# A change to a kernel

A Trainium2 kernel in raw Bass. Each change is traced through the code before it is run; then its result is given, and at the end why.

## The inputs

From the reference program:

~~~python
D_MODEL = 1024
BATCH = 1
SEQ = 256
DEPTH = 2
DEC_BATCH = 1
DEC_SEQ = 1024
PAST_LEN = 256
GRID_W = 64
EPS = 1e-6
ADA_CHUNKS = 6
DN_HEADS = 4
DN_DK = 128
DN_DV = 128
DN_CONV = 3
DN_CHUNK = 64
QK_WIDTH = DN_HEADS * DN_DK
V_WIDTH = DN_HEADS * DN_DV
POOL_WINDOWS = (2, 4, 8, 16)
POOL_GROUPS = 4
POOL_WIDTH = D_MODEL // 2
POOL_GW = POOL_WIDTH // POOL_GROUPS
OFF_Z = 2 * QK_WIDTH + V_WIDTH
OFF_AB = OFF_Z + V_WIDTH
OFF_POOL = OFF_AB + 4 * DN_HEADS
MIX0_IN = OFF_POOL + POOL_WIDTH
HY_WIDTH = D_MODEL
HY_ORDER = 2
HY_SHORT = 3
HY_EMB = 33
HY_BANDS = (HY_EMB - 1) // 2
HY_FFN = 64
HY_MAX_DECAY = math.log(1e-2) / 0.3
HY_MIN_DECAY = math.log(1e-2) / 1.5
FFN_HIDDEN = 2816
FFN_CONV = 3
kernel_name = 'hybrid_deltanet_pool_hyena_diffusion_step'
~~~

The reference program's inputs, by name, type and shape:

~~~text
x_prompt: float32 [1, 256, 1024]
x_sample: float32 [1, 1024, 1024]
state_l0_fwd: float32 [1, 4, 128, 128]
state_l0_bwd: float32 [1, 4, 128, 128]
c: float32 [1, 1024]
c_ctx: float32 [1024]
l0_ada_w: float32 [1024, 6144]
l0_ada_b: float32 [6144]
l0_norm1: float32 [1024]
l0_w_in: float32 [1024, 2576]
l0_dn_conv_w: float32 [3, 1536]
l0_dn_a_log: float32 [2, 4]
l0_dn_dt_bias: float32 [2, 4]
l0_dn_norm_w: float32 [128]
l0_pool_w: float32 [4, 128, 128]
l0_pool_scale: float32 [512]
l0_w_out: float32 [1024, 1024]
l0_norm2: float32 [1024]
l0_ffn_up: float32 [1024, 5632]
l0_ffn_conv_w: float32 [3, 3, 2816]
l0_ffn_conv_b: float32 [2816]
l0_ffn_down: float32 [2816, 1024]
l1_ada_w: float32 [1024, 6144]
l1_ada_b: float32 [6144]
l1_norm1: float32 [1024]
l1_w_in: float32 [1024, 3072]
l1_hy_short_w: float32 [3, 3072]
l1_hy_short_b: float32 [3072]
l1_hy_w1: float32 [33, 64]
l1_hy_b1: float32 [64]
l1_hy_w2: float32 [64, 64]
l1_hy_b2: float32 [64]
l1_hy_w3: float32 [64, 64]
l1_hy_b3: float32 [64]
l1_hy_w4: float32 [64, 4096]
l1_hy_freq: float32 [64]
l1_hy_bias: float32 [2, 1024]
l1_w_out: float32 [1024, 1024]
l1_norm2: float32 [1024]
l1_ffn_up: float32 [1024, 5632]
l1_ffn_conv_w: float32 [3, 3, 2816]
l1_ffn_conv_b: float32 [2816]
l1_ffn_down: float32 [2816, 1024]
final_norm: float32 [1024]
~~~

## The kernel

This version passes the check below. Parts that the changes do not touch are left out, as marked.

~~~python
import math
from contextlib import ExitStack
import concourse.bass as bass
import numpy as np
from concourse import mybir
F32 = mybir.dt.float32
F32R = mybir.dt.float32r
ALU = mybir.AluOpType
ACT = mybir.ActivationFunctionType
AX = mybir.AxisListType
P = 128
D = 1024
KD = D // P
NS, NP_ = 1024, 256
N = NS + NP_
# ... lines 16 to 21 left out
HEADS = 4
GRID_W = 64
ROWS = NS // GRID_W
# ... lines 25 to 34 left out
NCH = D // HC
# ... lines 36 to 65 left out
        for a, n, _ in GROUPS:
# ... lines 67 to 81 left out
    lo, hi = math.log(1e-2) / 1.5, math.log(1e-2) / 0.3
# ... lines 83 to 117 left out
    def __init__(self, sem, names, rounds=1, before=0):
        self.sem, self.names, self.rounds, self.before = sem, list(names), rounds, before
# ... lines 120 to 122 left out
    def at(self, step, round_=0):
        return self.before + round_ * len(self.names) + self.index[step] + 1
    def end(self):
        return self.before + self.rounds * len(self.names)
    def did(self, step, round_=0):
        self.made += 1
        assert self.before + self.made == self.at(step, round_), (self.names, step, round_, self.made)
        return self.sem, 1
def build(nc, A, OUT):
    with ExitStack() as ctx:
        def sem(name):
            return ctx.enter_context(nc.semaphore(name))
        pieces = []
        PS = ctx.enter_context(nc.psum_tensor("PS", [P, 8, 512], F32))
        PSF = PS[:, :, :].rearrange("p b n -> p (b n)")
        class Region:
            def __init__(self, a, b):
                self.a, self.b = a, b
            def take(self, *shape, dtype=F32):
                n = math.prod(shape)
                self.a = -(-self.a // 8) * 8
                assert self.a + n <= self.b, (self.a, n, self.b)
                pieces.append(nc.alloc_sbuf_tensor_at(f"piece{len(pieces)}", [P, n], dtype, offset=BASE + 4 * self.a))
                v = pieces[-1][:, :]
                self.a += n
                if len(shape) == 2:
                    v = v.rearrange("p (a b) -> p a b", b=shape[1])
                if len(shape) == 3:
                    v = v.rearrange("p (a b c) -> p a b c", b=shape[1], c=shape[2])
                return v
            def half(self, *shape):
                v = self.take(*shape, dtype=F32R)
                return v, v.bitcast(F32)
        XT_AT, HT_AT = 0, KD * N
        FIX_AT = HT_AT + 2 * KD * NH
        W_AT = FIX_AT + 1400
# ... lines 159 to 161 left out
        HH, HH32, HL = HHW[:, :, 0:N], HHW32[:, :, 0:N], HLW[:, :, 0:N]
        fix = Region(FIX_AT, W_AT)
        VC = fix.take(VTILES * P)
        ident = fix.take(P)
# ... lines 166 to 173 left out
        def psum(bank, n):
            return PSF[:, bank * 512:bank * 512 + n]
# ... lines 176 to 190 left out
            def at(self, k):
                return self.sem, self.before + 16 * k
        def ended(eng, *which):
            for s in which:
                eng.wait_ge(s.sem, s.end())
# ... lines 196 to 212 left out
        def _(sp):
            for dst, k in ((ident, 0), (ones, 1)):
                sp.dma_start(dst, A["k_squares"][:, k * P:(k + 1) * P]).then_inc(s_const, 16)
            for j, name in enumerate(("c", "c_ctx")):
                src = A[name].rearrange("a b -> (a b)") if name == "c" else A[name]
                sp.dma_start(CR[:, j, :], src.rearrange("(p k) -> p k", p=P)).then_inc(s_cond, 16)
            sp.wait_ge(ve0.sem, ve0.at("zero_rows"))
            for name, rows in VECTORS:
                src = A[name]
                src = src if len(src.shape) == 1 else (src.rearrange("a b -> (a b)") if len(src.shape) == 2 else src.rearrange("a b c -> (a b c)"))
                width = min(P, src.shape[0])
                src = src.rearrange("(r c) -> r c", c=width)
                at, done = VCOL[name], 0
# ... lines 226 to 259 left out
        def load_x(r, slots, pairs):
            XR = [r.take(D) for _ in range(slots)]
            SQX = [r.take(D) for _ in range(2)]
            s_x = [sem(f"x_landed{slots}_{i}") for i in range(slots)]
# ... lines 264 to 268 left out
            def fetch(eng, t):
                if t >= slots:
                    eng.wait_ge(pe.sem, pe.at("hi", t - slots))
                    eng.wait_ge(ac.sem, ac.at("square", t - slots))
                src = A["x_sample"][0, t * P:(t + 1) * P, :] if t < NS // P else A["x_prompt"][0, t * P - NS:(t + 1) * P - NS, :]
                eng.dma_start(XR[t % slots], src).then_inc(s_x[t % slots], 16)
            def turn(eng, t):
                eng.wait_ge(s_x[t % slots], 16 * (t // slots + 1))
                for half, who in ((0, ve), (1, ac)):
                    if t >= len(pairs):
                        eng.wait_ge(who.sem, who.at(("lo", "hi")[half], t - len(pairs)))
                    for k in range(4):
                        kk = 4 * half + k
                        m = eng.transpose(PS[:, bank(t) + half, k * P:(k + 1) * P], XR[t % slots][:, kk * P:(kk + 1) * P], ident)
                    m.then_inc(*pe.did(("lo", "hi")[half], t))
            def low_channels(eng, t):
                eng.wait_ge(pe.sem, pe.at("lo", t))
                eng.tensor_copy(XT[:, 0:4, t * P:(t + 1) * P], PS[:, bank(t), :].rearrange("p (k t) -> p k t", t=P)).then_inc(*ve.did("lo", t))
# ... lines 287 to 293 left out
                eng.wait_ge(pe.sem, pe.at("hi", t))
# ... lines 295 to 303 left out
        NA, LANES = 4, 4
# ... lines 305 to 310 left out
        def _(sp):
            for n in range(NA):
                for t in ((0, 1, 2), (3, 4, 5), (6, 7), (8, 9))[n]:
                    x_fetch(sp, t)
                src = A["l0_ada_w"].rearrange("(p k) n -> p k n", k=KD)[:, :, n * 512:(n + 1) * 512]
# ... lines 316 to 321 left out
        def _(pe):
            pe.wait_ge(ve00.sem, ve00.at("wide"))
            def rows(n):
                pe.wait_ge(s_aw[n % RAWS], 16 * (n // RAWS + 1))
                if n >= 2:
                    pe.wait_ge(veR.sem, veR.at("rows", n - 2))
# ... lines 328 to 332 left out
                pe.wait_ge(veR.sem, veR.at("rows", n))
# ... lines 334 to 346 left out
        def _(ve):
            def rows(n):
                ve.wait_ge(peA.sem, peA.at("rows", n))
                if n >= 2:
                    ve.wait_ge(peT0.sem, peT0.at("turn", n - 2))
                ve.tensor_copy(AR[n % 2], PS[:, 2 + n % 2, :]).then_inc(*veR.did("rows", n))
# ... lines 353 to 365 left out
        prev = [pe0, ve0, ve00, ac0, peA, peT0, veR, veM] + x_steps
        LO_ON_VE = (2, 5, 7)
        W_FREE = (W_AT, W_AT + 3 * N)
        def norm(prev, x_ready, squares, which, shift, early, order=range(KD)):
# ... lines 370 to 422 left out
            def _(eng):
# ... lines 424 to 428 left out
                for k in range(KD + 1):
# ... lines 430 to 435 left out
                    if k - 1 in LO_ON_VE:
                        eng.wait_ge(ac3.sem, ac3.at(f"p{k - 1}"))
                        for (a, n, j), g in zip(GROUPS, "sp"):
                            eng.scalar_tensor_tensor(HL[:, k - 1, a:a + n], T[(k - 1) % 4][:, a:a + n], shift(k - 1, j), HH32[:, k - 1, a:a + n],
                                                     ALU.add, ALU.subtract).then_inc(*ve2.did(f"lo_{g}{k - 1}"))
            @program("po")
            def _(eng):
# ... lines 443 to 448 left out
                for k in po_tiles:
                    eng.wait_ge(ac3.sem, ac3.at(f"hi{k}"))
                    eng.tensor_tensor(HL[:, k, :], T[k % 4], HH32[:, k, :], ALU.subtract).then_inc(*po.did(f"lo{k}"))
            return [pe, poS, ac, ac2, ac3, ve, ve2, po], wait_lo
        def first_norm(prev, shift, early):
# ... lines 454 to 476 left out
            def _(eng):
                ended(eng, *prev)
                eng.activation(SS, SS, ACT.Sqrt, scale=1.0 / D, bias=eps).then_inc(*ac2.did("root"))
                early["ac"](eng)
                for k in range(KD):
                    eng.wait_ge(ve2.sem, ve2.at(f"p{k}"))
                    for (a, n, j), g in zip(GROUPS, "sp"):
                        dst = (HH[:, k] if k in LO_ON_VE else T[k % 4])[:, a:a + n]
                        eng.activation(dst, T[k % 4][:, a:a + n], ACT.Identity, bias=shift(k, j)).then_inc(*ac3.did(f"{g}{k}"))
                    if k not in LO_ON_VE:
                        eng.wait_ge(ac3.sem, ac3.at(f"p{k}"))
                        eng.activation(HH[:, k, :], T[k % 4], ACT.Copy).then_inc(*ac3.did(f"hi{k}"))
            @program("ve")
            def _(eng):
                eng.wait_ge(ac2.sem, ac2.at("root"))
                ended(eng, *prev)
                eng.reciprocal(SS, SS).then_inc(*ve.did("inv"))
                eng.wait_ge(ve.sem, ve.at("inv"))
                eng.tensor_tensor(DIAG, over(ident, NT), bcast(SS, P), ALU.mult).then_inc(*ve.did("diag"))
                eng.wait_ge(pe.sem, pe.end())
                for k in range(KD + 1):
# ... lines 498 to 503 left out
                    if k - 1 in LO_ON_VE:
                        eng.wait_ge(ac3.sem, ac3.at(f"p{k - 1}"))
                        for (a, n, j), g in zip(GROUPS, "sp"):
                            eng.scalar_tensor_tensor(HL[:, k - 1, a:a + n], T[(k - 1) % 4][:, a:a + n], shift(k - 1, j), HH32[:, k - 1, a:a + n],
                                                     ALU.add, ALU.subtract).then_inc(*ve2.did(f"lo_{g}{k - 1}"))
            @program("po")
            def _(eng):
                early["po"](eng)
                for k in po_tiles:
                    eng.wait_ge(ac3.sem, ac3.at(f"hi{k}"))
# ... lines 514 to 526 stand in the diff
                pe = steps("pe_w", ["used"], count)
                ac = steps("ac_w", ["hi"], count)
                po = steps("po_w", ["lo"], count)
                def load(self, eng, i, src, shape):
# ... lines 531 to 537 stand in the diff
                    if i >= count:
                        return
# ... lines 540 to 556 stand in the diff
            xh, xl = halves_of
            for n_, (w, x) in enumerate(((wh, xh), (wh, xl), (wl, xh))):
                for b, (a, n) in enumerate(chunks):
                    m = eng.matmul(PS[:, bank + b, 0:n], w, x[:, a:a + n], start=first and n_ == 0, stop=last and n_ == 2)
            return m
        def mod(layer, part):
            return lambda k, j: MOD[:, layer, 8 * part + k, j:j + 1]
        def mixer_even(before_norm, prev, h_ready, early):
            x_r = Region(XT_AT, HT_AT)
            PO, KT = x_r.take(HEADS, N), x_r.take(HEADS, N)
            r = Region(W_AT, ARENA - 256)
            QT, VT = r.take(HEADS, N), r.take(HEADS, N)
            late_at = r.a
            late = Region(r.a, r.a + 8712)
            ring_at = Region(r.a, r.a + 6144)
            r.a += 6144
            PADN = N + 4
            PAD, CV = r.take(PADN), r.take(PADN)
# ... lines 575 to 579 left out
            OT = Region(XT_AT, HT_AT).take(HEADS, N)
            top = Region(W_AT, W_AT + 2 * HEADS * N)
            GAP = 8
            WU = GAP + NS + GAP + NP_ + GAP
            UPAD, PA, PB, INV = top.take(WU), top.take(WU), top.take(WU), top.take(N)
# ... lines 585 to 588 left out
            w_in = A["l0_w_in"].rearrange("(k p) n -> p k n", p=P)
# ... lines 590 to 597 left out
            ring = weight_ring(ring_at, n_t)
            NB, PER, ADA_TILES = 2 * (13 - NA), 3, 7
            BW = [Region(W_AT + 5248 + 2048 * i, W_AT + 5248 + 2048 * (i + 1)).take(KD, 256) for i in range(2)]
            BR = [Region(W_AT + 9344 + 256 * i, W_AT + 9344 + 256 * (i + 1)).take(256) for i in range(2)]
# ... lines 602 to 606 left out
            def fetch_half(eng, h):
                if h >= 2:
                    eng.wait_ge(peB.sem, peB.at("rows", h - 2))
                layer, m = divmod(NA + h // 2, 12)
                at = m * 512 + h % 2 * 256
                eng.dma_start(BW[h % 2], A[f"l{layer}_ada_w"].rearrange("(p k) n -> p k n", k=KD)[:, :, at:at + 256]).then_inc(s_aw[h % 2], 16)
            def half_rows(eng, h):
                eng.wait_ge(s_aw[h % 2], 16 * (h // 2 + 2))
                if h >= 2:
                    eng.wait_ge(acBr.sem, acBr.at("rows", h - 2))
# ... lines 617 to 619 left out
                m.then_inc(*peB.did("rows", h))
            def half_columns(eng, h):
                eng.wait_ge(acBr.sem, acBr.at("rows", h))
# ... lines 623 to 625 left out
                m.then_inc(*peBt.did("turn", h))
            def half_leaves(eng, h):
                eng.wait_ge(peB.sem, peB.at("rows", h))
                if h >= 2:
                    eng.wait_ge(peBt.sem, peBt.at("turn", h - 2))
                eng.activation(BR[h % 2], PS[:, 6 + h % 2, 0:256], ACT.Copy).then_inc(*acBr.did("rows", h))
            def modulation(eng):
# ... lines 633 to 641 left out
                for i in range(1, 2):
                    layer, second = divmod(i, 2)
# ... lines 644 to 646 left out
                for i in range(1, 2):
                    layer, second = divmod(i, 2)
# ... lines 649 to 780 left out
            def _(eng):
                for i, (kind, g, _) in enumerate(tiles):
# ... lines 783 to 814 left out
                    for a, n, j in GROUPS:
                        src = PSF[:, 1536 * (i % 2) + a:1536 * (i % 2) + a + n]
# ... lines 817 to 842 left out
            def _(eng):
# ... lines 844 to 846 left out
                for g, w in enumerate(WINDOWS):
                    eng.wait_ge(ac.sem, ac.at("p", g))
                    src = UPAD
                    for i in range(doubled[g]):
# ... lines 851 to 857 left out
                        src = dst
# ... lines 859 to 871 left out
                for i in range(12):
# ... lines 873 to 884 left out
                    for k in range(3):
                        wcol = vec("l0_dn_conv_w", 12 * k + pos[kind] + g)
                        src, dst = PAD[:, k:k + PADN - 2], CV[:, 1:PADN - 1]
# ... lines 888 to 907 left out
                eng.tensor_scalar(BT, BT, 1.0, None, ALU.add).then_inc(*veG.did("one"))
                eng.wait_ge(veG.sem, veG.at("one"))
# ... lines 910 to 916 left out
                eng.tensor_tensor(HL[:, 4 + g, :], PO[:, g, :], HH32[:, 4 + g, :], ALU.subtract).then_inc(*poP.did("lo", g))
# ... lines 918 to 949 left out
            def chunk(it, d):
                first, count = (0, NS // P) if it < NS // P else (NS // P, NP_ // P)
# ... lines 952 to 1055 left out
            def _(eng):
                ended(eng, *part1, *part2)
                eng.wait_ge(s_small, 64)
                for stage, d, it in SCHEDULE:
                    pe, ve, ac, po, bf, cc, c = pe_d[d], ve_d[d], ac_d[d], po_d[d], B[d], C[d], chunk(it, d)
                    v = int(stage[1:]) if stage[1:].isdigit() else 0
                    def tt(step, out, a, b, op):
# ... lines 1063 to 1215 left out
            def _(eng):
                ended(eng, *part3)
                def out_step(i, k, first, last):
                    eng.wait_ge(*((poH.sem, poH.at("lo", k)) if k < HEADS else (poP.sem, poP.at("lo", k - 4))))
# ... lines 1220 to 1238 left out
                first, last = HEADS, HEADS - 1
# ... lines 1240 to 1266 left out
            def _(eng):
# ... lines 1268 to 1276 left out
                for i in range(HEADS):
                    eng.wait_ge(veH.sem, veH.at(f"mul{i}2"))
                    eng.activation(HH[:, i, :], OT[:, i, :], ACT.Copy).then_inc(*acHi.did("hi", i))
# ... lines 1280 to 1282 left out
            def _(eng):
                ended(eng, *part3)
                eng.wait_ge(s_zb, 32)
                for i in range(HEADS):
                    eng.wait_ge(acH.sem, acH.at("sq", i))
                    eng.scalar_tensor_tensor(OT[:, i, :], OT[:, i, :], vec("l0_dn_norm_w"), ZT[:, i, :], ALU.mult, ALU.mult).then_inc(*veH.did(f"gate{i}"))
# ... lines 1289 to 1291 left out
                def diagonal(i):
                    if i >= 2:
                        eng.wait_ge(peHb.sem, peHb.at("b", 3 * (i - 2) + 2))
                    eng.tensor_tensor(DIAG[i % 2], over(ident, NT), bcast(SS[:, NT * i:NT * (i + 1)], P), ALU.mult).then_inc(*veH.did(f"diag{i}"))
# ... lines 1296 to 1309 left out
                for i, m in enumerate(OUT_ORDER):
# ... lines 1311 to 1313 left out
                    for a, n, j in GROUPS:
                        at = 1536 * (i % 2) + a
                        eng.scalar_tensor_tensor(XT[:, m, a:a + n], PSF[:, at:at + n], MOD[:, 0, 16 + m, j:j + 1],
# ... lines 1317 to 1319 left out
            def _(eng):
                ended(eng, *part3)
                ring_out.lo(eng, 1)
                for i in range(HEADS):
                    eng.wait_ge(acHi.sem, acHi.at("hi", i))
                    eng.tensor_tensor(HL[:, i, :], OT[:, i, :], HH32[:, i, :], ALU.subtract).then_inc(*poH.did("lo", i))
                for i in range(2, KD):
                    ring_out.lo(eng, i)
            part4 = [peH, peHb, acH, acHr, acHi, veH, poH]
# ... lines 1329 to 1355 stand in the diff
                    m.then_inc(*ring.pe.did("used", i))
# ... lines 1357 to 1367 stand in the diff
                ended(eng, *prev)
                eng.wait_ge(*x_back)
                for i in range(KD):
                    eng.wait_ge(ring.pe.sem, ring.pe.at("used", i))
                    for a, n, j in GROUPS:
                        at = 1536 * (i % 2) + a
                        eng.scalar_tensor_tensor(XT[:, i, a:a + n], PSF[:, at:at + n], MOD[:, layer, 16 + i, j:j + 1],
# ... lines 1375 to 1378 left out
            return x_ready, range(KD), w_free, [ring.pe, ring.ac, ring.po, ve], out_rows, ring, ve
# ... lines 1380 to 1382 left out
        def conv_glu(layer, x_in, order, w_free, prev, out_rows, ring_before, x_steps, tail=None):
            order = list(order)
            r = Region(W_AT, ARENA)
# ... lines 1386 to 1391 left out
            sq_r = Region(squares_at, r.a)
            SQ = [sq_r.take(N), sq_r.take(N)]
            DIAG = Region(squares_at + N, squares_at + 2 * N).take(NT, P)
            CV, RS = r.take(N), r.take(N)
            GRID = (ROWS + 2) * (GRID_W + 2)
            PAD = r.take(GRID + NP_ + 2)
            if layer == 0:
                QW = r.take(KD, P)
                assert r.a <= W_AT + LATE + OUT_EVEN + 1024
            r.a = W_AT + LATE + OUT_EVEN + 1024
            HI1, LO1, RAW = r.half(1024), r.half(1024), r.take(1024)
            HI0, LO0 = r.half(1024), r.half(1024)
            SSQ, BA, BG = r.take(NT), r.take(2), r.take(2)
            SQ.append(Region(HT_AT + (KD - EARLY_U) * NH, HT_AT + (KD - EARLY_U + 1) * NH).take(N))
            inner = PAD[:, 0:GRID].rearrange("p (r c) -> p r c", c=GRID_W + 2)[:, 1:ROWS + 1, 1:GRID_W + 1]
            line = PAD[:, GRID + 1:GRID + 1 + NP_]
# ... lines 1408 to 1431 left out
            veU = steps("ve_norm_u", [f"c{q}" for q in range(KD)] + [f"d{q}" for q in range(KD)] + sum([[f"s{q}", f"p{q}"] for q in range(KD)], []))
# ... lines 1433 to 1527 left out
            def shape(item):
# ... lines 1529 to 1532 left out
            def _(eng):
                ended(eng, *w_free)
                for i, (kind, j, m) in enumerate(items):
                    if kind == "d":
                        a, b = GROUPS_OF[j][0] * P, (GROUPS_OF[j][-1] + 1) * P
                        src = down[a:b, m * 2 * P:(m + 1) * 2 * P].rearrange("(k p) n -> p k n", p=P)
                    else:
                        c = (HIDDEN if kind == "g" else 0) + j * P
                        src = upv[:, :, c:c + P]
# ... lines 1542 to 1545 left out
                            eng.wait_ge(peQ.sem, peQ.at("rows", q - 1))
# ... lines 1547 to 1550 left out
            def turn(eng, q):
                eng.wait_ge(acQ.sem, acQ.at("rows", q))
                at_ = P + 2 * (q // 2)
                eng.matmul(PS[:, 6 + q % 2, at_:at_ + 2], QR[q % 2], SEL, start=True, stop=True).then_inc(*peQt.did("turn", q))
# ... lines 1555 to 1594 left out
                        eng.wait_ge(po.sem, po.at("lo", tiles[-1]))
# ... lines 1596 to 1615 left out
                        eng.wait_ge(peQ.sem, peQ.at("rows", q))
                        if q >= 2:
                            eng.wait_ge(peQt.sem, peQt.at("turn", q - 2))
# ... lines 1619 to 1646 left out
                        eng.wait_ge(ac.sem, ac.at("hi", j))
                        (_, hh), (hl, _) = HIDS[j % SLOTS]
                        eng.tensor_tensor(hl, CV, hh, ALU.subtract).then_inc(*po.did("lo", j))
            @program("ve")
            def _(eng):
                ended(eng, *prev)
                eng.memset(PAD, 0.0).then_inc(*veZ.did("pad"))
                for i, (kind, j, mp) in enumerate(items):
# ... lines 1655 to 1669 left out
                    if kind == "a":
# ... lines 1671 to 1675 left out
                            eng.wait_ge(po.sem, po.at("lo", j - 1))
# ... lines 1677 to 1679 left out
                        for k in range(9):
                            w = vec(w_name, k * KH + j)
                            src = grid[:, k // 3:k // 3 + ROWS, k % 3:k % 3 + GRID_W]
# ... lines 1683 to 1687 left out
                        for k in range(3):
                            w = vec(w_name, (3 + k) * KH + j)
                            src, dst = PAD[:, GRID + k:GRID + k + NP_], CV[:, NS:N]
# ... lines 1691 to 1721 left out
        JOBS = [(c, order) for c in range(NCH) for order in range(2)]
# ... lines 1723 to 1749 left out
        N_TREE = 20
# ... lines 1751 to 1760 left out
        N_FOLD = 14
# ... lines 1762 to 1813 left out
        def mixer_hyena(before_norm, prev, h_ready, early):
# ... lines 1815 to 1825 left out
            HD = r.take(NPOS)
            PADN = N + 4
            ring_from = r.a
            ring_at, r.a = Region(r.a, r.a + 5 * 1024), r.a + 5 * 1024
            PAD, CV = r.take(PADN), [r.take(PADN) for _ in range(2)]
            STG = r.take(NT, P)
            m_r = Region(XT_AT, HT_AT)
            FEAT, ARG, TMP, RED, MLPW = m_r.take(NPOS), m_r.take(512), m_r.take(512), [m_r.take(512) for _ in range(2)], m_r.take(3, FFN64)
            n_t, nj = 6 * NCH, len(JOBS)
# ... lines 1835 to 1837 left out
            filt_dram = {"s": nc.dram_tensor("filters_s", (len(JOBS), P, 17, HC), F32, kind="Internal").ap(),
                         "p": nc.dram_tensor("filters_p", (len(JOBS), P, 5, HC), F32, kind="Internal").ap()}
            s_x, s_mlp, s_k, s_c = sem("x_spilled"), sem("mlp_landed"), sem("hyena_tables_landed"), sem("hyena_chunk_landed")
# ... lines 1841 to 1843 left out
            ALL_LEAVES = [(g, l) for g in "sp" for l in range(len(LEAVES[g]) + 1)]
# ... lines 1845 to 1878 left out
            place = {(id(st), step, rnd): q for q, (st, step, rnd) in enumerate(small)}
# ... lines 1880 to 1886 left out
            def leaf_slot(f, g, l):
                count = f * len(ALL_LEAVES) + ALL_LEAVES.index((g, l))
# ... lines 1889 to 1895 left out
            def _(eng):
# ... lines 1897 to 1911 left out
                for n in range(n_t + 1):
# ... lines 1913 to 1917 left out
                    if n in LEAF_AT:
                        f = LEAF_AT[n]
                        for q, (g, l) in enumerate(ALL_LEAVES):
# ... lines 1921 to 1924 left out
                            rows = 1 if last else 2
# ... lines 1926 to 1944 left out
            def _(eng):
                def mlp(f, c):
# ... lines 1947 to 1949 left out
                    src = FEAT if f == 0 else HD
# ... lines 1951 to 1983 left out
                def turn(n):
                    eng.wait_ge(veW.sem, veW.at("c2", n))
                    for tt in range(NT):
                        at = 1 + tt * P + (2 if tt >= NS // P else 0)
                        m = eng.transpose(PS[:, 3 * (n % 2) + tt // 4, (tt % 4) * P:(tt % 4 + 1) * P], CV[n % 2][:, at:at + P], ident)
                    m.then_inc(*peT.did("t", n))
# ... lines 1990 to 2025 left out
            def _(eng):
# ... lines 2027 to 2034 left out
                def leaf(f, g, l):
# ... lines 2036 to 2039 left out
                    buf, stored, count = leaf_slot(f, g, l)
# ... lines 2041 to 2089 left out
            def _(eng):
# ... lines 2091 to 2101 left out
                    eng.tensor_scalar(TMP[half], ARG[half], 1 / (2 * math.pi), MAGIC, ALU.mult, ALU.add).then_inc(*ve.did("turns", i))
                    eng.wait_ge(ve.sem, ve.at("turns", i))
                    eng.tensor_scalar(TMP[half], TMP[half], MAGIC, None, ALU.subtract).then_inc(*ve.did("whole", i))
                    eng.wait_ge(ve.sem, ve.at("whole", i))
                    eng.scalar_tensor_tensor(ARG[half], TMP[half], -TWO_PI_HI, ARG[half], ALU.mult, ALU.add).then_inc(*ve.did("hi", i))
                    eng.wait_ge(ve.sem, ve.at("hi", i))
                    if i >= 2:
                        eng.wait_ge(acM.sem, acM.at("sin", i - 2))
                    eng.scalar_tensor_tensor(red[half], TMP[half], -TWO_PI_LO, ARG[half], ALU.mult, ALU.add).then_inc(*ve.did("lo", i))
                    eng.wait_ge(ve.sem, ve.at("lo", i))
# ... lines 2112 to 2128 left out
                for n in range(n_t + 1):
# ... lines 2130 to 2136 left out
                    if n < n_t:
# ... lines 2138 to 2141 left out
                        for k in range(3):
                            wcol = vec("l1_hy_short_w", 24 * k + col)
                            src, dst = PAD[:, k:k + PADN - 2], CV[n % 2][:, 1:PADN - 1]
# ... lines 2145 to 2171 left out
            Z, X = [z_0, mid.take(NT, HC)], mid.take(NT, HC)
            QUEUE = [(c + i, order) for c in range(0, NCH, 2) for order in range(2) for i in range(2)]
            assert len(QUEUE) == nj
            XB = [X] * (nj - 1) + [Z[0]]
            turns = [k for k, (c, order) in enumerate(QUEUE) if order]
# ... lines 2177 to 2181 left out
            peZ, peI, acC, veC, veU, smC = {}, {}, {}, {}, {}, {}
            veT0 = steps("ve_conv_first_tree", [f"zt{i}" for i in range(N_TREE)])
            veT = steps("ve_conv_tree", [f"zt{i}" for i in range(N_FOLD)], nj - 1)
            acZ = steps("ac_conv_turned", sum([[f"n{l + 1}", f"w{l}"] for l, _, _ in PAIRS], []), nj - 1)
            ORDER = {"s": (2, 3, 4, 5, 6, 7, 0, 1), "p": (0, 1)}
            BACK = [("s", 2), ("s", 3), ("p", 0), ("p", 1)] + [("s", l) for l in ORDER["s"][2:]]
# ... lines 2188 to 2197 left out
            peO, acO, veO = steps("pe_turn", ["t0", "t1"], NCH), steps("ac_turn", ["hi0", "hi1"], NCH), steps("ve_turn", ["lo0", "lo1"], NCH)
# ... lines 2199 to 2208 left out
            def wait_conv_bank(eng, g, k, kind, l):
                item = ORDER[g].index(l) + (len(ORDER[g]) if kind == "i" else 0) - N_BANKS[g]
                if item >= len(ORDER[g]):
                    eng.wait_ge(acC[g].sem, acC[g].at(f"i{ORDER[g][item - len(ORDER[g])]}", k))
                elif item >= 0:
                    eng.wait_ge(veC[g].sem, veC[g].at(taken(g, ORDER[g][item]), k))
                elif k:
                    before = [l_ for l_ in ORDER[g] if bank_of(g, "i", l_) == bank_of(g, kind, l)][-1]
                    eng.wait_ge(acC[g].sem, acC[g].at(f"i{before}", k - 1))
            def first_loads(eng):
# ... lines 2219 to 2226 left out
                for i, stored in enumerate(s_leaf):
                    eng.wait_ge(stored, 16 * len(range(i, nj * len(ALL_LEAVES), len(LEAF))))
# ... lines 2229 to 2242 left out
            def leaf_forward(eng, g, l, k):
                wait_conv_bank(eng, g, k, "z", l)
                if g == "s":
                    K, T = KB2[k % 2]["s"], TB2[k % 2]["s"]
                    rhs = [[T[:, 2 * l + u, :] for u in range(2)]]
                    if k == 0:
                        eng.wait_ge(veT0.sem, veT0.at(leaf_step[l]))
                    elif l < 2:
                        eng.wait_ge(veT.sem, veT.at(f"zt{2 + l}", k - 1))
# ... lines 2252 to 2255 left out
                else:
                    rhs = [[Z[k % 2][:, NS // P + u, :] for u in range(2)]]
                transform(eng, bank_of(g, "z", l), matrices(FW, l, False), *rhs).then_inc(*peZ[g].did(f"z{l}", k))
            def scaled(eng, k):
                T = TB2[k % 2]["s"]
                for l, th, made in PAIRS:
                    eng.wait_ge(veT.sem, veT.at(f"zt{made}", k - 1))
                    eng.activation(row(T, 2 * l + 2, 2), row(T, 2 * l, 2), ACT.Copy, scale=-math.sin(th)).then_inc(*acZ.did(f"n{l + 1}", k - 1))
                    eng.wait_ge(acZ.sem, acZ.at(f"n{l + 1}", k - 1))
                    eng.activation(row(T, 2 * l, 2), row(T, 2 * l, 2), ACT.Copy, scale=math.sin(th)).then_inc(*acZ.did(f"w{l}", k - 1))
            def start_tree(eng, k):
                c, order = QUEUE[k]
# ... lines 2268 to 2272 left out
                if k == 1:
                    ended(eng, ring.pe)
                eng.wait_ge(s_z[k % 2], 16 * (c // 2 + 1))
                if k >= 2:
                    for g in "ps":
                        eng.wait_ge(veU[g].sem, veU[g].at("gate", k - 2))
                if k:
# ... lines 2280 to 2285 stand in the diff
                eng.wait_ge(s_tok, 16 * n_t)
                eng.dma_start(IV.rearrange("p a b -> p (a b)"), A["k_inv8"]).then_inc(s_iv, 16)
                eng.dma_start(Z[1], tok_dram[0, 1]).then_inc(s_z[1], 16)
                eng.dma_start(X, tok_dram[1, 0]).then_inc(s_xg, 16)
                for k, (c, order) in enumerate(QUEUE):
                    if k + 1 < nj:
                        for g in "ps":
                            eng.wait_ge(veC[g].sem, veC[g].at(taken(g, last_leaf(g)), k))
                            eng.dma_start(HB[g], filt_dram[g][JOBS.index(QUEUE[k + 1])]).then_inc(s_h[g], 16)
                    if order and c + 2 < NCH:
                        eng.wait_ge(*tree_made(k))
                        eng.wait_ge(peZ["p"].sem, peZ["p"].at("z1", k))
                        eng.dma_start(Z[k % 2], tok_dram[0, c + 2]).then_inc(s_z[k % 2], 16)
                    if k + 1 == nj - 1:
                        eng.wait_ge(*tree_made(k))
                        eng.wait_ge(peZ["p"].sem, peZ["p"].at("z1", k))
                        eng.dma_start(XB[k + 1], tok_dram[2, QUEUE[k + 1][0]]).then_inc(s_xl, 16)
                        for g in "ps":
                            eng.wait_ge(veU[g].sem, veU[g].at("gate", k))
                        eng.dma_start(XT, spill).then_inc(s_x, 16)
                    elif k + 1 < nj:
                        if order:
                            eng.wait_ge(peO.sem, peO.at("t1", c))
                        else:
                            for g in "ps":
                                eng.wait_ge(veU[g].sem, veU[g].at("gate", k))
                        eng.dma_start(X, tok_dram[1 + QUEUE[k + 1][1], QUEUE[k + 1][0]]).then_inc(s_xg, 16)
            @program("pe")
            def _(eng):
                def inverse(g, l, k):
                    K = KB2[k % 2][g]
                    wait_conv_bank(eng, g, k, "i", l)
                    eng.wait_ge(smC[g].sem, smC[g].at(f"im{l - l % 2}", k))
                    transform(eng, bank_of(g, "i", l), matrices(IV, l, True), [K[:, 2 * l, :], K[:, 2 * l + 1, :]]).then_inc(*peI[g].did(f"i{l}", k))
                def turn(k):
                    c = QUEUE[k][0]
# ... lines 2322 to 2329 stand in the diff
                for k, (c, order) in enumerate(QUEUE):
                    if k == 0:
                        eng.wait_ge(acT.sem, acT.end())
                        rest = ORDER["s"][3:]
                    else:
                        eng.wait_ge(s_z[k % 2], 16 * (c // 2 + 1))
                        if order:
                            eng.wait_ge(veU["p"].sem, veU["p"].at("gate", k - 2))
# ... lines 2338 to 2340 left out
                    for l in rest:
                        if k - 2 in turns and l in (ORDER["s"][0], ORDER["s"][3]):
                            eng.wait_ge(veO.sem, veO.at(f"lo{ORDER['s'].index(l) // 3}", QUEUE[k - 2][0]))
                        leaf_forward(eng, "s", l, k)
                    if k == 0:
                        eng.wait_ge(s_iv, 16)
                    for g, l in BACK:
                        inverse(g, l, k)
# ... lines 2349 to 2374 stand in the diff
            def _(eng):
                for rnd in range(nj):
                    for g, a in BACK[::2]:
                        kr, ki, tr, ti = quarters(KB2[rnd % 2][g], TB2[rnd % 2][g], a)
# ... lines 2379 to 2384 stand in the diff
                    ve, K, T, H = veC[g], KB2[rnd % 2][g], TB2[rnd % 2][g], HB[g]
                    eng.wait_ge(s_h[g], 16 * (rnd + 1))
                    for l, n in batches:
                        bank = bank_of(g, "z", l)
                        both = PS[:, bank:bank + n, :].rearrange("p n (u c) -> p n u c", u=2)
                        keep, other = (b[:, 2 * l:2 * (l + n), :].rearrange("p (n u) c -> p n u c", u=2) for b in (K, T))
                        if l == 0:
                            near = ends(H, 2 * len(LEAVES[g]))
                        else:
                            near = H[:, 2 * l:2 * (l + n), :].rearrange("p (n u) c -> p n u c", u=2)[:, :, 0:1, :].to_broadcast([P, n, 2, HC])
                        cross = H[:, 2 * l:2 * (l + n), :].rearrange("p (n u) c -> p n u c", u=2)[:, :, 1:2, :].to_broadcast([P, n, 2, HC])
                        eng.wait_ge(peZ[g].sem, peZ[g].at(f"z{l + n - 1}", rnd))
                        eng.tensor_tensor(keep, both, near, ALU.mult).then_inc(*ve.did(f"near{l}", rnd))
                        eng.tensor_tensor(other, both, cross, ALU.mult).then_inc(*ve.did(f"cross{l}", rnd))
                def spread(k):
# ... lines 2400 to 2406 stand in the diff
                    eng.wait_ge(veU[g].sem, veU[g].at(last, k))
                    eng.wait_ge(*((s_xg, 16 * (k + 1)) if k < nj - 1 else (s_xl, 16)))
                    f, n = FIRST[g], T_OF[g]
                    eng.scalar_tensor_tensor(row(dst, f, n), row(TB2[k % 2][g], 0, n), scale, row(XB[k], f, n), ALU.mult, ALU.mult).then_inc(*veU[g].did("gate", k))
                for k in range(nj):
                    eng.wait_ge(*tree_made(k))
# ... lines 2413 to 2415 left out
                    if k + 1 < nj:
                        start_tree(eng, k + 1)
                    if k - 1 in turns and k < nj - 1:
                        spread(k - 1)
                    K, T, TP_ = KB2[k % 2]["s"], TB2[k % 2]["s"], TB2[k % 2]["p"]
                    eng.wait_ge(acC["p"].sem, acC["p"].at(f"i{last_leaf('p')}", k))
                    eng.tensor_tensor(row(TP_, 0, 2), row(TP_, 0, 2), row(TP_, 2, 2), ALU.add).then_inc(*veU["p"].did("it0", k))
                    gate("p", k, "it0", 4.0)
                    eng.wait_ge(acC["s"].sem, acC["s"].at(f"i{last_leaf('s')}", k))
                    untree(eng, veU["s"], "it", k, K, T)
                    gate("s", k, f"it{N_INV - 1}", 1.0)
# ... lines 2427 to 2433 stand in the diff
        before, early = prev, {}
        prev, h_ready = norm(prev, x_ready, W_FREE, 2, mod(1, 0), early)
        class FinalRows:
            def __init__(self):
                h, hl = Region(HT_AT, HT_AT + 5 * NH), Region(HT_AT + KD * NH, HT_AT + (KD + 5) * NH)
                self.SQ = [h.take(N) for _ in range(5)] + [hl.take(N) for _ in range(KD - 5)]
# ... lines 2440 to 2452 left out
        x_ready, prev = conv_glu(1, *mixer_hyena(before, prev, h_ready, early), tail=final_rows)
        def store(prev, x_ready):
            r = Region(W_AT, ARENA)
# ... lines 2456 to 2468 left out
            def sums(eng, b):
                for tt in range(*PARTS[b]):
                    m = eng.matmul(PS[:, SUMS + b, tt:tt + 1], SQ[0][:, tt * P:(tt + 1) * P], ones[:, 0:1], start=True, stop=True)
                m.then_inc(*pen.did(f"sum{b}"))
            def turn(eng, t, half):
                for k in range(4):
                    m = eng.transpose(PS[:, pairs[t % EARLY] + half, k * P:(k + 1) * P], XT[:, 4 * half + k, t * P:(t + 1) * P], ident)
                m.then_inc(*pe.did(("lo", "hi")[half], t))
# ... lines 2477 to 2491 left out
                        eng.wait_ge(who.sem, who.at(("lo", "hi")[half], t - EARLY))
# ... lines 2493 to 2506 left out
                    eng.wait_ge(pe.sem, pe.at("lo", t))
                    eng.tensor_scalar(OR[t][:, 0:512], PS[:, pairs[t % EARLY], :], RS[:, t:t + 1], None, ALU.mult).then_inc(*ve.did("lo", t))
# ... lines 2509 to 2520 left out
                    eng.wait_ge(pe.sem, pe.at("hi", t))
# ... lines 2522 to 2529 left out
                    eng.wait_ge(ve.sem, ve.at("lo", t))
                    eng.wait_ge(ac.sem, ac.at("hi", t))
# ... lines 2532 to 2557 left out
def kernel(**inputs):
# ... lines 2559 to 2561 left out
    arrays, A, OUT = {}, {}, {}
    for name, a in {**inputs, **constants()}.items():
        a = np.ascontiguousarray(a)
        arrays[f"in_{name}"] = a
        A[name] = nc.dram_tensor(f"in_{name}", a.shape, mybir.dt.from_np(a.dtype), kind="ExternalInput").ap()
    for name, shape in _OUTS.items():
        OUT[name] = nc.dram_tensor(f"out_{name}", shape, F32, kind="ExternalOutput").ap()
# ... lines 2569 to 2571 left out
~~~

## The check

Each version is built for the chip and then run in the instruction-level simulator with its race detector on. The run must end, and the outputs must be finite and agree with the reference within bounds. A version can fail by a data race, a semaphore race, a deadlock, NaN or inf, wrong values, a read of memory that it has not written, or a refusal by the build. The simulator fills memory that was never written with NaN and refuses most reads of bytes that still belong to an earlier tile.

## Change 1, to the kernel above

~~~diff
--- before.py
+++ after.py
@@ -514,13 +514,13 @@
                     eng.tensor_tensor(HL[:, k, :], T[k % 4], HH32[:, k, :], ALU.subtract).then_inc(*po.did(f"lo{k}"))
             return [pe, ac2, ac3, ve, ve2, po], wait_lo
         LATE = 8 * N
-        OUT_ODD, OUT_EVEN = 24, 4032
+        OUT_ODD, OUT_EVEN = 168, 4032
         class Rows:
             def __init__(self):
                 self.pe = steps("pe_out_rows", [f"row{k}" for k in range(6)])
                 self.after_tile = lambda eng, i: None
         spill = nc.dram_tensor("x_spill", (P, KD, N), F32, kind="Internal").ap()
-        def weight_ring(region, count, raws=2, slots=None, name="w"):
+        def weight_ring(region, count, raws=2, slots=None, name="w", first=None):
             RAW, HI, LO = slots or ([region.take(1024) for _ in range(raws)], [region.half(1024) for _ in range(2)], [region.half(1024) for _ in range(2)])
             class Ring:
                 landed = [Landing(f"{name}_landed{i}", len(range(i, count, raws))) for i in range(raws)]
@@ -531,7 +531,9 @@
                     if i >= raws:
                         eng.wait_ge(self.po.sem, self.po.at("lo", i - raws))
                         eng.wait_ge(self.ac.sem, self.ac.at("hi", i - raws))
-                    eng.dma_start(self.view(RAW[i % raws], shape), src).then_inc(self.landed[i % raws].sem, 16)
+                    eng.dma_start(self.view(self.slots(i)[0], shape), src).then_inc(self.landed[i % raws].sem, 16)
+                def slots(self, i):
+                    return first if first and i == 0 else (RAW[i % raws], HI[i % 2], LO[i % 2])
                 def view(self, slot, shape):
                     return slot[:, 0:shape[0] * shape[1]].rearrange("p (a b) -> p a b", b=shape[1])
                 def hi(self, eng, i, n=1024):
@@ -540,17 +542,19 @@
                     eng.wait_ge(*self.landed[i % raws].at(i // raws + 1))
                     if i >= 2:
                         eng.wait_ge(self.pe.sem, self.pe.at("used", i - 2))
-                    eng.activation(HI[i % 2][0][:, 0:n], RAW[i % raws][:, 0:n], ACT.Copy).then_inc(*self.ac.did("hi", i))
+                    raw, hi, _ = self.slots(i)
+                    eng.activation(hi[0][:, 0:n], raw[:, 0:n], ACT.Copy).then_inc(*self.ac.did("hi", i))
                 def lo(self, eng, i, n=1024):
                     if i >= count:
                         return
                     eng.wait_ge(self.ac.sem, self.ac.at("hi", i))
-                    eng.tensor_tensor(LO[i % 2][0][:, 0:n], RAW[i % raws][:, 0:n], HI[i % 2][1][:, 0:n], ALU.subtract)\
-                        .then_inc(*self.po.did("lo", i))
+                    raw, hi, lo = self.slots(i)
+                    eng.tensor_tensor(lo[0][:, 0:n], raw[:, 0:n], hi[1][:, 0:n], ALU.subtract).then_inc(*self.po.did("lo", i))
                 def ready(self, eng, i):
                     eng.wait_ge(self.po.sem, self.po.at("lo", i))
                 def get(self, i, shape):
-                    return self.view(HI[i % 2][0], shape), self.view(LO[i % 2][0], shape)
+                    _, hi, lo = self.slots(i)
+                    return self.view(hi[0], shape), self.view(lo[0], shape)
             return Ring()
         def product(eng, bank, weights, halves_of, first, last, chunks=CHUNKS):
             wh, wl = weights
@@ -1329,27 +1333,35 @@
             def x_ready(eng, k):
                 eng.wait_ge(veP.sem, veP.at("p", OUT_ORDER.index(k)))
             return x_ready, OUT_ORDER, part3 + part4, part4 + [ring_out.pe, ring_out.ac, ring_out.po, veP], out_rows, ring_out, veP
-        def project(weight, w_free, prev, layer, x_back):
+        def out_ring(first_at):
             even, odd = Region(W_AT + LATE + OUT_EVEN, ARENA), Region(W_AT + LATE + OUT_ODD, W_AT + LATE + OUT_EVEN)
             raws, his, los = [r.take(1024) for r in (even, odd)], [r.half(1024) for r in (even, odd)], [r.half(1024) for r in (even, odd)]
-            ring = weight_ring(None, KD, 2, (raws, his, los))
+            return weight_ring(None, KD, 2, (raws, his, los), first=(first_at.take(1024), first_at.half(1024), first_at.half(1024)))
+        def project(ring, weight, first_free, ring_free, w_free, prev, layer, x_back, row_wait, last_turns):
             ve = steps("ve_proj", ["s", "p"], KD)
             out_rows = Rows()
             wv = weight.rearrange("(k p) n -> p k n", p=P)
             @program("sp")
             def _(eng):
-                ended(eng, *w_free)
+                ended(eng, *first_free)
                 for i in range(KD):
+                    if i == 1:
+                        ended(eng, *ring_free)
                     ring.load(eng, i, wv[:, :, i * P:(i + 1) * P], (KD, P))
             @program("pe")
             def _(eng):
-                ended(eng, *prev)
                 for i in range(KD):
                     ring.ready(eng, i)
                     if i >= 2:
                         eng.wait_ge(ve.sem, ve.at("p", i - 2))
                     wh, wl = ring.get(i, (KD, P))
+                    if i == 1:
+                        ended(eng, *prev)
                     for k in range(KD):
+                        if i == 0:
+                            if k == KD // 2:
+                                last_turns(eng)
+                            row_wait(eng, k)
                         m = product(eng, 3 * (i % 2), (wh[:, k, :], wl[:, k, :]), (HH[:, k], HL[:, k]), k == 0, k == KD - 1)
                         if i == KD - 1 and k < 6:
                             m.then_inc(*out_rows.pe.did(f"row{k}"))
@@ -1357,11 +1369,12 @@
             @program("ac")
             def _(eng):
                 ended(eng, *w_free)
-                for i in range(KD):
+                for i in range(2, KD):
                     ring.hi(eng, i)
             @program("po")
             def _(eng):
-                for i in range(KD):
+                ended(eng, *prev)
+                for i in range(1, KD):
                     ring.lo(eng, i)
             @program("ve")
             def _(eng):
@@ -2280,6 +2293,12 @@
                     fold_tree(eng, veT, "zt", k - 1, Z[k % 2], KB2[k % 2]["s"], TB2[k % 2]["s"])
                 else:
                     tree(eng, veT0, "zt", 0, Z[0], 0, Z[0], 0, KB2[0]["s"], TB2[0]["s"])
+            w_ring = out_ring(Region(W_AT + 3200, W_AT + 7552))
+            LATE_TURNS = (nj - 2, nj - 1)
+            def pieces(k, half):
+                if k not in LATE_TURNS:
+                    return [(0, N, psum(3 * half, N))]
+                return [(0, NS, psum(3 + 3 * half, NS)), (NS, NP_, PSF[:, 5 * 512 + half * NP_:5 * 512 + (half + 1) * NP_])]
             @program("sp")
             def _(eng):
                 ended(eng, *part1)
@@ -2322,8 +2341,6 @@
                     for g in "ps":
                         eng.wait_ge(veU[g].sem, veU[g].at("gate", k))
                     for half in range(2):
-                        if k == turns[-1]:
-                            eng.wait_ge(veO.sem, veO.at(f"lo{half}", c - 1))
                         for tt in range(NT):
                             m = eng.transpose(PS[:, 3 * half + tt // 4, (tt % 4) * P:(tt % 4 + 1) * P], XB[k][:, tt, half * P:(half + 1) * P], ident)
                         m.then_inc(*peO.did(f"t{half}", c))
@@ -2349,26 +2366,51 @@
                     if k - 1 in turns and k < nj - 1:
                         eng.wait_ge(acC["s"].sem, acC["s"].at(f"i{last_leaf('s')}", k))
                         turn(k - 1)
-                eng.wait_ge(acC["s"].sem, acC["s"].end())
                 for g in "ps":
-                    eng.wait_ge(veU[g].sem, veU[g].end())
-                turn(nj - 2)
-                turn(nj - 1)
+                    eng.wait_ge(acC[g].sem, acC[g].end())
+            def last_turns(eng):
+                for k in LATE_TURNS:
+                    c = QUEUE[k][0]
+                    for g in "ps":
+                        eng.wait_ge(veU[g].sem, veU[g].at("gate", k))
+                    def one(at, tt, half):
+                        return eng.transpose(PSF[:, at:at + P], XB[k][:, tt, half * P:(half + 1) * P], ident)
+                    for half in range(2):
+                        if k == nj - 1:
+                            eng.wait_ge(veO.sem, veO.at(f"lo{half}", c - 1))
+                        if half == 0:
+                            for tt in range(NS // P):
+                                one(1536 + tt * P, tt, half)
+                            if k == nj - 1:
+                                eng.wait_ge(veO.sem, veO.at("lo1", c - 1))
+                            for q in range(4):
+                                m = one(5 * 512 + q * P, NS // P + q % 2, q // 2)
+                        else:
+                            for tt in range(NS // P):
+                                m = one(3072 + tt * P, tt, half)
+                        m.then_inc(*peO.did(f"t{half}", c))
             @program("ac")
             def _(eng):
                 def spread(k):
                     c = QUEUE[k][0]
                     for half in range(2):
                         eng.wait_ge(peO.sem, peO.at(f"t{half}", c))
-                        eng.activation(HH[:, 2 * c + half, :], psum(3 * half, N), ACT.Copy).then_inc(*acO.did(f"hi{half}", c))
+                        for a, n, src in pieces(k, half):
+                            m = eng.activation(HH[:, 2 * c + half, a:a + n], src, ACT.Copy)
+                        m.then_inc(*acO.did(f"hi{half}", c))
                 for k, (c, order) in enumerate(QUEUE):
                     for g, l in BACK:
                         eng.wait_ge(peI[g].sem, peI[g].at(f"i{l}", k))
                         eng.activation(row(TB2[k % 2][g], 2 * l, 2), PS[:, bank_of(g, "i", l), :], ACT.Copy).then_inc(*acC[g].did(f"i{l}", k))
+                        if k == nj - 1 and (g, l) == BACK[4]:
+                            w_ring.hi(eng, 0)
                     if k + 1 < nj:
                         scaled(eng, k + 1)
                     if k - 1 in turns and k < nj - 1:
                         spread(k - 1)
+                w_ring.hi(eng, 1)
+                for g in "ps":
+                    eng.wait_ge(veU[g].sem, veU[g].end())
                 spread(nj - 2)
                 spread(nj - 1)
             @program("po")
@@ -2379,6 +2421,7 @@
                         eng.wait_ge(veC[g].sem, veC[g].at(taken(g, a + 1), rnd))
                         eng.tensor_tensor(kr, kr, ti, ALU.subtract).then_inc(*smC[g].did(f"re{a}", rnd))
                         eng.tensor_tensor(ki, ki, tr, ALU.add).then_inc(*smC[g].did(f"im{a}", rnd))
+                w_ring.lo(eng, 0)
             @program("ve")
             def _(eng):
                 def multiply(g, rnd, batches):
@@ -2400,7 +2443,9 @@
                     c = QUEUE[k][0]
                     for half in range(2):
                         eng.wait_ge(acO.sem, acO.at(f"hi{half}", c))
-                        eng.tensor_tensor(HL[:, 2 * c + half, :], psum(3 * half, N), HH32[:, 2 * c + half, :], ALU.subtract).then_inc(*veO.did(f"lo{half}", c))
+                        for a, n, src in pieces(k, half):
+                            m = eng.tensor_tensor(HL[:, 2 * c + half, a:a + n], src, HH32[:, 2 * c + half, a:a + n], ALU.subtract)
+                        m.then_inc(*veO.did(f"lo{half}", c))
                 def gate(g, k, last, scale):
                     order = QUEUE[k][1]
                     dst = XB[k] if order else Z[k % 2]
@@ -2427,7 +2472,10 @@
                 spread(nj - 2)
                 spread(nj - 1)
             done = [peO, acO, veO, veT0, veT, acZ] + [x[g] for x in (peZ, peI, acC, veC, smC, veU) for g in "sp"]
-            return project(A["l1_w_out"], done, done, 1, (s_x, 32))
+            ring_free = [veT0, veT] + [x[g] for x in (peZ, peI, veC) for g in "sp"]
+            def row_wait(eng, k):
+                eng.wait_ge(veO.sem, veO.at(f"lo{k % 2}", k // 2))
+            return project(w_ring, A["l1_w_out"], [veC["s"]], ring_free, done, done, 1, (s_x, 32), row_wait, last_turns)
         before, early = prev, {}
         prev, h_ready = first_norm(prev, mod(0, 0), early)
         x_ready, prev = conv_glu(0, *mixer_even(before, prev, h_ready, early))
~~~

### Trace

1. Hunks in order.
 - `OUT_ODD` goes from 24 to 168.
 - `weight_ring` gains `first` and `slots(i)`, so tile 0 may have its own raw/hi/lo buffers.
 - `project` is split into `out_ring` and `project`. sp waits `first_free` and then `ring_free`. pe drops its opening wait and calls `row_wait` and `last_turns` inside i = 0. ac starts at i = 2 and po at i = 1.
 - The first slots of `w_ring` sit at W_AT+3200..7552, and `pieces` gives a new PSUM layout for k = nj-2 and nj-1.
 - `turn` loses its `veO` wait. The last turns move to banks 3 to 7.
 - ac gains `w_ring.hi(0)`, `hi(1)` and a wait for `veU`. po gains `lo(0)`. ve spreads by pieces.
 - `ring_free` and `row_wait` are defined.

2. Numbers: `HH[:, 2 * c + half]` with 8 tiles gives NCH = 4 and HC = 256, so nj = 8. QUEUE is (0,0),(1,0),(0,1),(1,1),(2,0),(3,0),(2,1),(3,1) and turns = [2,3,6,7]. `k - 1 in turns and k < nj - 1` runs turn(2) at k = 3 and turn(3) at k = 4. LATE_TURNS = (6,7) are the remaining two. `peO` therefore counts c = 0,1,2,3 in order, and `did` agrees.

3. First slots: the region is 4352 words and three takes use 3072. 4352 = 17 * 256, which is the size of one partition of `filters_s`, so the place looks like `HB["s"]`. The line that allocates it is left out. Load 0 waits `ended(veC["s"])`, whose last `near`/`cross` reads are the final reads of H for g = "s". The last DMA into `HB["s"]` was awaited by `s_h` before those reads. On that reading the reuse is ordered.

4. Odd and even slots: odd holds 3072 words from 168 to 3240, below 4032. `ring_free` names veT0, veT, peZ, peI and veC, but not acC, smC or veU. Could load 1, hi(1) or load 2 overwrite something that `untree` or `gate` still reads? Those read KB2, TB2 and XB. Their offsets are left out, so this cannot be closed here. HI[0], LO[0] and LO[1] are safer: hi(2) follows `ended(eng, *w_free)` with done, and lo(1) follows `ended(eng, *prev)`. The shift by 144 words suggests that a neighbour was measured.

5. Ring counts: ac makes hi 0, hi 1, then 2..7. po makes lo 0, then 1..7. `landed[0].at(1)` is load 0 and `landed[1].at(1)` is load 1. Load 2 waits lo 0 and hi 0 and lands as the second of slot 0, after hi 0 has passed its wait, so the count is not shared in flight. `get(0)` and `hi(0)` both take `first`. hi(2) waits `used` 0. F32R outputs come from ACT and Pool as before, all in SBUF.

6. Can hi(0) on ac deadlock? It stands after the copy for BACK[4] = ("s",4) in round 7. It needs load 0, which needs all of `veC["s"]`, which needs peZ of round 7. The pe queue issues the forwards of round 7 before its inverses, and the acC waits of those forwards reach only earlier rounds. sp before load 0 waits gate 6, which needs acC of round 6. No edge returns to hi(0).
 hi(1) needs load 1, which needs peI end. The last inverses wait for acC items and smC, both ahead of hi(1). lo(0) comes after the smC work on po. There is no cycle.

7. pe at the end of the mixer waits acC end for both groups, so every conv bank has been drained. `project` then waits lo 0. Product 0 writes banks 0, 1 and 2. k = 0..3 need `veO` for c = 0 and 1, made in rounds 3 and 4. At k = 4 `last_turns` runs, then `row_wait(4)` asks for lo0 of c = 2. ac's spread waits hi(1) and veU end, and ve's spread follows its gates. Neither waits for product 0, so this is clear.

8. Turn layout, k = 6: half 0 writes 1536 + tt*128 for tt 0..7, banks 3 and 4. Then bank 5 is filled with q = 0..3: tiles 8, 9 of half 0 and tiles 8, 9 of half 1. Half 1 writes 3072 + tt*128, banks 6 and 7. `pieces(6,0)` reads psum(3,1024) and bank 5 columns 0..255. `pieces(6,1)` reads psum(6,1024) and bank 5 columns 256..511. The values match.
 k = 7: banks 3 and 4 wait lo0 of c = 2, bank 5 waits lo1, and banks 6 and 7 wait lo1. A pe write never meets a reader, because bank 5 is filled wholly before t0. The open accumulation in banks 0 to 2 is untouched by transposes in other banks.

9. Is bank 5 shared by two readers? ac after hi0 goes on to hi1: banks 6 and 7, then bank 5. ve on hi0 starts lo0: banks 3 and 4, then bank 5. Nothing orders the two bank 5 reads. The Trainium skill's PSUM page counts two engines reading one bank and quadrant at once as a collision on the chip. As a memory race it is read against read, so no value changes in a simulator. Whether the check flags it is not printed. Filling all four prompt tiles before t0 keeps pe writes away from readers but leaves the reads free. This stays open as the main hazard.

10. One increment for two pieces: on ac and ve, `m.then_inc` is on the second piece. The PSUM page states that ScalarE and VectorE queues are strict FIFO, and the same page ties the increment to an instruction's completion. The second piece of one pipeline ends after the first. The detector's view of this is not shown.

11. HH and HL rows 4..7: the old order also wrote c = 2 rows before turn(7) read `XB[7]` = Z[0]. ac now has an explicit veU wait before writing HH, and ve's HL writes wait for `acO`, which follows that wait. Product 1 uses banks 3 to 5 and comes after `ended(eng, *prev)`, which holds peO, acO and veO. Removing the `veO` wait from `turn` touches only k = 7, which now has it in `last_turns`.

12. After the product: could the next phase overwrite the first slots? conv_glu's sp loads queue behind load 7, which waits lo 5, so hi 5 and used 3, hence used 0. Squares of x need `used` 0 as well, through `ve_proj`. Both close.

13. Weighing: counts, cycles and PSUM contents agree. The riskiest new access is the shared bank 5, where pe writes are closed by `veO.at("lo1", c - 1)` and only reads overlap. Second is the early load into the odd and even slots under `ring_free`, with its layout unseen. No certain fault appears, so a pass is the forecast, and a race is the likely failure if there is one.

Verdict before the run: it passes the check (chance of passing: 66 in 100).

### Result

The version failed with a data race.

~~~text
PsumBankConflict: PSUM bank conflict (core 0): DVE READ(PS) and the earlier Activation READ(PS) both use PSUM bank 5, partitions 0-31, and nothing orders them: the earlier instruction is Activation instruction #1358 and engine DVE is only synchronized with Activation instructions through #1356.
Prior Instruction I-31247 : ACT Activation out=[dt.float32r@piece1_50_set+7444:[[10272, 128], [1, 256]]] in=[dt.float32@PS_set+2816:[[4096, 128], [1, 256]], 0, 1, 0] func=ActivationFunctionType.Copy  update:S[ac_turn]++1
Current Instruction I-27251 : DVE TensorTensor out=[dt.float32r@piece2_51_set+6160:[[10272, 128], [1, 256]]] in=[dt.float32@PS_set+2560:[[4096, 128], [1, 256]], dt.float32@piece1_50_set+6160:[[10272, 128], [1, 256]]] op=AluOpType.subtract  update:S[ve_turn]++1
~~~

## Trying a fix

Step 9 found it. `PS_set+2816` is 5*512 + 256, the prompt piece of `hi1` (Activation #1358); `PS_set+2560` is that of `lo0`. DVE's wait on `hi0` reaches only #1356. `spread` on ac must wait for `lo0` before its half 1 prompt copy, in both late turns.

~~~diff
--- before.py
+++ after.py
@@ -2397,4 +2397,6 @@
                         eng.wait_ge(peO.sem, peO.at(f"t{half}", c))
                         for a, n, src in pieces(k, half):
+                            if half and a:
+                                eng.wait_ge(veO.sem, veO.at("lo0", c))
                             m = eng.activation(HH[:, 2 * c + half, a:a + n], src, ACT.Copy)
                         m.then_inc(*acO.did(f"hi{half}", c))
~~~

The Activation read of columns 256 to 511 now follows both DVE pieces of `lo0`; `lo1` already waits for `hi1`, and pe orders the next late turn by `lo1`. `lo0` needs only `hi0`, made earlier, so no cycle forms, and no count changes. Early turns have only a = 0 and keep their form. The remaining risk is a later hidden fault in the ring slots or the following phase, whose layouts are left out. Chance of passing: 82 in 100.

The patched version passed the check.

The pass confirms that the wait removes the bank 5 conflict and that no fault was hidden behind it in the simulator; the patched version was not run on a chip. The patch cures the fault. It gives up only the overlap of ac's half 1 prompt copy with ve's `lo0`; ac's half 1 sample copy, from banks 6 and 7, may still run beside `lo0`. The early load and the late turns stay.

## Why change 1 failed

The rule is the one in the Trainium skill's PSUM page: two engines may not be on one bank and quadrant at once, reads against reads included. The page measured ScalarE and VectorE reads raising `PSUM_COLLISION`, mostly with wrong data, so results on a chip can be wrong when they overlap. Before the change, `psum(3 * half, N)` kept half 0 in banks 0 to 2 and half 1 in banks 3 to 5.

The trace in hindsight. Step 9 found the exact pair and wrote "Nothing orders the two bank 5 reads". It then discounted it: "As a memory race it is read against read, so no value changes in a simulator". Step 13 repeated "only reads overlap" and ranked no fault as certain. Step 9 had called this the main hazard and had left open whether the check flags it, yet the forecast was a pass. The missing order is certain from the printed loops, since `hi0` cannot cover an instruction of half 1.

Step 13 rightly named `veO.at("lo1", c - 1)` as closing the pe writes to bank 5. That wait orders pe's writes for k = 7 against earlier readers and says nothing about ac against ve within one turn. A comparison with the old bank layout would have shown the loss.

Step 4's open doubt about `ring_free` concerns lines that the patched version keeps; they passed there in the simulator.

To carry over. When a change packs parts of two pipelined halves into one PSUM bank, check every pair of engines on the same quadrant of that bank, reads against reads included. A semaphore for the first half does not order the other engine's access for the second.
